# A change to a kernel

A Trainium2 kernel in raw Bass. Each change is traced through the code before it is run; then its result is given, and at the end why.

## The inputs

From the reference program:

~~~python
D_MODEL = 1024
BATCH = 1
SEQ = 512
DEPTH = 1
DEC_BATCH = 8
DEC_SEQ = 4
PAST_LEN = 1024
PAGE_SIZE = 128
HEAD_DIM = 64
NSA_WIDTH = 3 * D_MODEL // 4
NSA_HEADS = NSA_WIDTH // HEAD_DIM
NSA_GROUPS = 2
NSA_HPG = NSA_HEADS // NSA_GROUPS
CMP_LEN = 32
CMP_STRIDE = 16
CMP_HID = 64
SLC_BLOCK = 64
N_SELECT = 16
WINDOW = 512
Q_BLOCK = 64
FORCE_SCORE = 1e4
RWKV_WIDTH = 3 * D_MODEL // 4
RWKV_HEAD_DIM = 64
RWKV_HEADS = RWKV_WIDTH // RWKV_HEAD_DIM
DECAY_LORA = 64
ICL_LORA = 64
GATE_LORA = 128
RWKV_SPLITS = (RWKV_WIDTH, RWKV_WIDTH, RWKV_WIDTH, DECAY_LORA, ICL_LORA, GATE_LORA)
RWKV_PROJ = 3 * RWKV_WIDTH + DECAY_LORA + ICL_LORA + GATE_LORA
GN_EPS = 64e-5
MEM_TOKENS = 256
MEM_HEADS = 4
MEM_WIDTH = D_MODEL // 2
MEM_HEAD_DIM = MEM_WIDTH // MEM_HEADS
N_BRANCHES = 3
D_FF = ((-(-8 * D_MODEL // 3) + 255) // 256) * 256
NSA_KV_COLS = 3 * 2 * NSA_GROUPS * HEAD_DIM
RMS_EPS = 1e-6
kernel_name = 'nsa_rwkv7_memory_hybrid_step'
~~~

The reference program's inputs, by name, type and shape:

~~~text
x_prompt: float32 [1, 512, 1024]
x_sample: float32 [8, 4, 1024]
cache_cmp_k: float32 [1, 80, 128, 2, 64]
cache_cmp_v: float32 [1, 80, 128, 2, 64]
cache_slc_k: float32 [1, 80, 128, 2, 64]
cache_slc_v: float32 [1, 80, 128, 2, 64]
cache_win_k: float32 [1, 8, 512, 2, 64]
cache_win_v: float32 [1, 8, 512, 2, 64]
state_rwkv_shift: float32 [1, 8, 2560]
state_rwkv_wkv: float32 [1, 8, 12, 64, 64]
cache_mem_k: float32 [1, 8, 256, 4, 128]
cache_mem_v: float32 [1, 8, 256, 4, 128]
page_table: int32 [8, 8]
mem_prompt: float32 [1, 256, 1024]
attn_norm: float32 [1, 1024]
w_in: float32 [1, 1024, 7716]
cmp_pe_k: float32 [1, 32, 64]
cmp_w1_k: float32 [1, 2048, 64]
cmp_b1_k: float32 [1, 64]
cmp_w2_k: float32 [1, 64, 64]
cmp_pe_v: float32 [1, 32, 64]
cmp_w1_v: float32 [1, 2048, 64]
cmp_b1_v: float32 [1, 64]
cmp_w2_v: float32 [1, 64, 64]
rwkv_mu: float32 [1, 2560]
rwkv_w0: float32 [1, 768]
rwkv_w2: float32 [1, 64, 768]
rwkv_a0: float32 [1, 768]
rwkv_a2: float32 [1, 64, 768]
rwkv_g2: float32 [1, 128, 768]
rwkv_kk: float32 [1, 768]
rwkv_ka: float32 [1, 768]
rwkv_rk: float32 [1, 12, 64]
rwkv_ln_g: float32 [1, 768]
rwkv_ln_b: float32 [1, 768]
mem_norm: float32 [1, 1024]
w_mem_kv: float32 [1, 1024, 1024]
w_o_nsa: float32 [1, 768, 1024]
w_o_rwkv: float32 [1, 768, 1024]
w_o_mem: float32 [1, 512, 1024]
w_out: float32 [1, 1024, 1024]
ffn_norm: float32 [1, 1024]
w_gate: float32 [1, 1024, 2816]
w_up: float32 [1, 1024, 2816]
w_down: float32 [1, 2816, 1024]
final_norm: float32 [1024]
~~~

## The kernel

This version passes the check below. Parts that the changes do not touch are left out, as marked.

~~~python
import numpy as np
from contextlib import ExitStack
import concourse.bass as bass
from concourse import mybir
F32 = mybir.dt.float32
I32 = mybir.dt.int32
BF16 = mybir.dt.bfloat16
ALU = mybir.AluOpType
ACT = mybir.ActivationFunctionType
AX = mybir.AxisListType.X
P = 128
D = 1024
KT = D // P
TP, TS = 512, 32
T = TP + TS
HALF_T = T // 2
QT = TP // P
HD = 64
NG, HPG = 2, 6
NB, NQ = 8, 4
# ... lines 21 to 25 left out
CMP = 16
NC_P = TP // CMP - 1
NC_S = PAST // CMP - 1
PAIRS = 6
C = 64
NCH = TP // C
# ... lines 32 to 37 left out
T_Q, T_KV, T_MQ, N_IN = 0, 6, 12, 16
R_R, R_K, R_V, R_LORA, R_GD, N_RW = 0, 6, 12, 18, 19, 20
# ... lines 40 to 51 left out
SEG = {}
# ... lines 53 to 63 left out
def constants():
    c = np.zeros((P, N_CONST), np.float32)
    def put(name, a):
        lo, hi = SEG[name]
        a = np.asarray(a, np.float32)
        a = a.reshape(a.shape[0], -1)
        assert a.shape[1] == hi - lo, (name, a.shape)
        c[:a.shape[0], lo:hi] = a
    p = np.arange(P)[:, None]
    put("ident", np.eye(P))
    put("causal", np.where(np.arange(P)[None] <= p, 0, NEG))
    ends = np.arange(NC_P) * CMP + 2 * CMP - 1
    seen = ends[None, None] <= (np.arange(QT)[None, :, None] * P + p[:, :, None])
    put("cmpmask", np.where(seen, 0, NEG))
    put("cmp01", seen)
    row_b, row_q, row_real = p // 32, p % 4, (p % 32) < HPG * NQ
    tok = np.arange(TS)[None]
    new = [(tok // NQ == row_b + 4 * half) & (tok % NQ <= row_q) for half in range(2)]
    put("newmask", np.concatenate([np.where(m, 0, NEG) for m in new], 1))
    put("winfirst", np.where(np.arange(NQ)[None] >= row_q, 0, NEG))
    put("winnew", np.concatenate([np.where(m, 0, NEG) for m in new], 1))
    put("headsum", (p // HD) == (np.arange(P)[None] // HD))
    same = (row_b == row_b.T) & (row_q == row_q.T) & row_real & row_real.T
    put("samequery", same)
    put("blockno", np.tile(np.arange(1, 15), (P, 1)))
    def gram(n, allowed):
        s, t = np.arange(n)[:, None], np.arange(n)[None]
        strict, incl = allowed(s, t) & (s < t), allowed(s, t) & (s <= t)
        return np.block([[incl, strict], [incl, strict]])
    def tri(n, allowed, levels):
        t, s = np.arange(n)[:, None], np.arange(n)[None]
# ... lines 95 to 100 left out
    every = lambda s, t: (s >= 0) & (t >= 0)
    mine = lambda s, t: s // NQ == t // NQ
    put("gram_p", gram(C, every))
    put("tri_p", tri(C, every, (2, 4, 8, 16, 32)))
    put("x2t_p", np.tile(tri(C, every, (1,))[:C].T, (2, 1)))
# ... lines 106 to 112 stand in the diff
def tiles(w):
    k, m = w.shape
    return w.reshape(k // P, P, m // P, P).transpose(2, 1, 0, 3).reshape(m // P, P, k)
def layout(i):
    f = lambda n: np.asarray(i[n])
# ... lines 118 to 139 left out
    chunks = lambda n: f(n)[0].reshape(N_PHYS, PAGE // CMP, CMP, P).transpose(0, 3, 2, 1).reshape(N_PHYS, P, PAGE)
# ... lines 141 to 143 left out
    w1 = np.stack([f(f"cmp_w1_{n}")[0].reshape(2, CMP, HD, HD).transpose(2, 1, 0, 3) for n in "kv"], 1)
# ... lines 145 to 198 left out
def bc(ap, axis, n):
    a = ap.unsqueeze(axis)
    shape = list(a.shape)
    shape[axis] = n
    return a.to_broadcast(shape)
class Steps:
    def __init__(self, engine, sem):
        self.engine, self.sem, self.n = engine, sem, 0
# ... lines 207 to 210 left out
def program(nc, A):
    with ExitStack() as ctx:
# ... lines 213 to 216 left out
        acc = [ctx.enter_context(nc.psum_tensor(f"acc{n}", [P, 2, 512], F32)) for n in range(4)]
# ... lines 218 to 229 left out
        def region(start, *shape):
            if start is None:
                start = at[0]
            n = int(np.prod(shape))
            at[0] = start + n
            assert at[0] <= 35200, at[0]
            ap = work[:, KT * T + start:KT * T + start + n]
            names = "abcd"[:len(shape)]
            if len(shape) == 1:
                return ap
            return ap.rearrange(f"p ({' '.join(names)}) -> p {' '.join(names)}",
                                **dict(zip(names[1:], shape[1:])))
        def const(name, rows=P):
            lo, hi = SEG[name]
            return cst[0:rows, lo:hi]
        def v(name, k, n=1):
            return vec[:, VEC[name] + k:VEC[name] + k + n]
        ident = const("ident")
# ... lines 248 to 272 left out
        pe_cols = region(None, 2, 16)
        b1 = region(None, 1)
        w2 = region(None, HD)
        att1 = at[0]
        w1_rows = region(att1, 2, 16, HD)
# ... lines 278 to 283 left out
        pre_bias = small[:, 94:95]
# ... lines 285 to 324 left out
        R_BT = at[0]
# ... lines 326 to 331 left out
        shift9 = region(None, 20, NB)
        shift_now = region(None, 20, 1 + NB)
# ... lines 334 to 343 left out
        pend = const("pend").rearrange("p (a c) -> p a c", a=PAIRS)
# ... lines 345 to 347 left out
        xT = region(R_BT, KT, T)
# ... lines 349 to 357 left out
        rz = region(0, 2, N_RW * T)
        def r_z(feats, i, t0, n):
            return rz[feats, :, i * T + t0:i * T + t0 + n]
# ... lines 361 to 363 left out
        XX = region(None, 2, 2, PAIRS * C).rearrange("p q x (i c) -> p q x i c", c=C)
        X = lambda par, i: XX[:, par, 0, i, :]
        XT = lambda par, i: XX[:, par, 1, i, :]
        Y = region(None, PAIRS, C)
        w_tm = region(None, PAIRS, C)
# ... lines 369 to 379 stand in the diff
        ones = region(None, P)
        assert at[0] <= att0
        yT = region(smp0, PAIRS, T)
        G = 3 * T
        assert at[0] + 2 * G <= smp1
# ... lines 385 to 405 left out
        staged, tb_mm, tv_mm, bk_rows, v_rows, gram_mm, gram_out, xt_made, x_mm, x_out, y_mm, y_out = map(
            sem, ("staged", "tb_mm", "tv_mm", "bk_rows", "v_rows", "gram_mm", "gram_out", "xt_made", "x_mm", "x_out",
# ... lines 408 to 410 left out
        fill_mm, fill_out = sem("fill_mm"), sem("fill_out")
        ws_mm, ws_out, uvb_done, uvb_used, wkv_done = map(
            sem, ("ws_mm", "ws_out", "uvb_done", "uvb_used", "wkv_done"))
# ... lines 414 to 434 left out
        cp_mm, cp_done = sem("cp_mm"), sem("cp_done")
# ... lines 436 to 445 left out
        N_FILL = N_IN + 3 * KT
        PLAN, PLANNED = {}, [0]
        def plan(key, steps):
            PLAN[key] = (PLANNED[0], PLANNED[0] + steps)
            PLANNED[0] += steps
        def filled(key):
            assert PLAN[key][1] % (2 * KT) == 0
            return PLAN[key][1] // (2 * KT)
        plan(("lo", -1), 4)
        for i in range(PAIRS):
            plan(("lo", i), 6 if i else 2)
            plan(("kn", i), 6)
        for i in range(PAIRS):
            plan(("ex", i), 28 if i else 34)
        plan(("ex", PAIRS), 10)
        assert PLANNED[0] == 2 * KT * N_IN
# ... lines 462 to 476 stand in the diff
        def leveled(c):
            return 5 * c
        qm_out = nc.dram_tensor("query_features", (P, 10, T), F32, kind="Internal").ap()
        rwkv_out = nc.dram_tensor("rwkv_rows", (P, PAIRS, T), F32, kind="Internal").ap()
        gate_rows = nc.dram_tensor("gate_rows", (36, TS), F32, kind="Internal").ap()
        gates_out = nc.dram_tensor("branch_gates", (KT, P, 3, T), F32, kind="Internal").ap()
# ... lines 483 to 487 left out
        NPC = PAGE // CMP
# ... lines 489 to 491 left out
        def _(sp):
# ... lines 493 to 522 left out
                for n in range(NPG):
                    sp.dma_start(k_pages[K_BUF[p]][:, b, n].rearrange("p k c -> p (k c)"),
                                 A["pages"][bass.ds(ids[n], 1), :, 0:3, :].rearrange("a p k c -> p (a k c)"))\
                      .then_inc(k_in[K_BUF[p]], 16)
            def window_keys(p):
# ... lines 528 to 534 stand in the diff
                    page_keys(0, 0, pages_of(0, 0))
                    page_keys(0, 1, pages_of(0, 1))
                    window_keys(0)
                n = f - N_IN
                to = (qm_out[:, f] if f < T_KV else A["kvT"][f - T_KV] if f < T_MQ else
# ... lines 540 to 542 left out
                sp.wait_ge(fill_out, 2 * f + 2)
                sp.dma_start(to, fill_now[:, f % 2, :]).then_inc(spilled[f % 2], 16)
            for n in range(2):
                sp.wait_ge(spilled[n], 16 * N_FILL // 2)
# ... lines 547 to 594 left out
        def _(pool):
# ... lines 596 to 606 left out
            store(pool.dma_start(A["win_kT_out"][:, :, 0:WIN - NQ], A["win_kT"][:, :, NQ:WIN]))
            store(pool.dma_start(A["win_v_out"][:, 0:WIN - NQ, :], A["win_v"][:, NQ:WIN, :]))
# ... lines 609 to 612 left out
            even, odd = slice(0, HD), slice(HD, P)
# ... lines 614 to 632 left out
            pool.wait_ge(tv_mm, NCH)
            own(pool.memset(v_now[even, :, 0:TS], 0.0))
            own(pool.memset(v_now[odd, :, TS:2 * TS], 0.0))
            stage(NCH, TP, TS)
            pool.wait_ge(staged, NCH + 1)
# ... lines 638 to 644 stand in the diff
            pool.dma_start(qT, qm_out[:, 0:6]).then_inc(in_back, 16)
            pool.wait_ge(o_mm, NCH + 1)
            for g in range(2):
                pool.dma_start(w1[g * HD:(g + 1) * HD].rearrange("p a c h -> p a (c h)"), A["cmp_w1"]).then_inc(cmp_in, 16)
            pool.dma_start(pe_cols, A["cmp_pe"]).then_inc(cmp_in, 16)
            pool.dma_start(b1, A["cmp_b1"]).then_inc(cmp_in, 16)
            pool.dma_start(w2, A["cmp_w2"]).then_inc(cmp_in, 16)
            pool.wait_ge(gates_stored, 16)
            for g in range(NG):
                pool.dma_start(grep[g * HD:(g + 1) * HD].rearrange("p n t -> p (n t)"),
                               bc(gate_rows[g * 18:(g + 1) * 18].rearrange("n t -> (n t)"), 0, HD)).then_inc(cmp_in, 16)
            for i in range(PAIRS):
                pool.wait_ge(wkv_sum, i + 1)
                pool.tensor_tensor(S_out[:, i], S_out[:, i], bc(pend[:, i, NCH:], 2, C), ALU.mult).then_inc(wkv_done, 1)
            pool.wait_ge(wkv_done, PAIRS)
            pool.dma_start(w1_rows, A["cmp_w1_rows"]).then_inc(cmp_in, 16)
# ... lines 661 to 671 left out
            pool.tensor_copy(q_rows[:, :, 0:HPG * NQ].rearrange("p b (r q) -> p b r q", q=NQ),
                             qT[:, :, TP:T].rearrange("p r (b q) -> p b r q", q=NQ))
            pool.tensor_copy(new_k, in_all[:, T_SK:T_WK + 1:T_WK - T_SK, TP:T])
            pool.tensor_copy(new_mq, mqT[:, :, TP:T]).then_inc(sq_done, 1)
            pool.wait_ge(sq_done, 1)
            pool.dma_start(A["win_kT_out"][:, :, WIN - NQ:WIN].rearrange("b p q -> p b q"),
                           new_k[:, 1, :].rearrange("p (b q) -> p b q", q=NQ)).then_inc(wkv_stored, 16)
            for b in range(NB):
                pool.dma_start(A["win_v_out"][b, WIN - NQ:WIN, :], v_tm[b * NQ:(b + 1) * NQ, 1, QT, :])\
                    .then_inc(wkv_stored, 16)
            pool.wait_ge(wkv_stored, 16 * (NB + 3))
# ... lines 683 to 704 left out
            for n in range(2):
                pool.wait_ge(spilled[n], 16 * N_FILL // 2)
# ... lines 707 to 722 left out
        def _(pe):
# ... lines 724 to 728 left out
            def settle():
                pe.sem_inc(pe_passed, 1)
# ... lines 731 to 782 left out
            def fill(key):
                for at_ in range(*PLAN.get(key, (0, 0))):
                    f, step = divmod(at_, 2 * KT)
                    half, k = divmod(step, KT)
                    if step == 0:
                        fill_w[0] = weights(S_IN + f)
                    if k == 0 and f:
                        pe.wait_ge(fill_out, 2 * f + half - 1)
                    mm = pe.matmul(acc[3][:, half, 0:HALF_T], fill_w[0][:, k, :], hT[:, k, half * HALF_T:(half + 1) * HALF_T],
                                   start=k == 0, stop=k == KT - 1)
                    if step == KT - 1:
                        mm.then_inc(fill_mm, 1)
                    elif step == 2 * KT - 1:
                        mm.then_inc(slot_used, 1)
# ... lines 797 to 800 left out
            for i in range(PAIRS):
# ... lines 802 to 812 left out
                tokens(2, const("headsum"), k_sq[:, i % 2, :]).then_inc(kn_mm, 1)
                fill(("kn", i))
            for i in range(PAIRS):
# ... lines 816 to 821 left out
                tokens(2, const("headsum"), rk_r[:, i % 2, :]).then_inc(bo_mm, 1)
            fill(("ex", PAIRS))
            both = lambda n: acc[n][:].rearrange("p a c -> p (a c)")
            feats = (slice(0, HD), slice(HD, P))
            def heads(n):
                return slice(0, n), slice(n, 2 * n)
            def crossed():
                for e in range(2):
                    for k in range(3):
                        yield e, 0, k, k
                        yield 1 - e, 1, k, 3 + k
            def turn_bk(c, n):
                pe.wait_ge(staged, c + 1)
                if c:
                    pe.wait_ge(x_out, solved(c))
# ... lines 837 to 856 left out
            def solve_first(c, n):
                rows, par = heads(n), c % 2
# ... lines 859 to 867 left out
            def solve_y(c, n, l):
                rows, par = heads(n), c % 2
                pe.wait_ge(x_out, solved(c) + l + 1)
# ... lines 871 to 875 left out
            def solve_x(c, n, l, last):
                rows, par = heads(n), c % 2
# ... lines 878 to 888 left out
            def from_uv(c, n):
                rows, par = heads(n), c % 2
# ... lines 891 to 908 left out
            def out_u(c, n):
                rows, par = heads(n), c % 2
                pe.wait_ge(w_out, c + 1)
                pe.wait_ge(x_out, solved(min(c, NCH)) + (6 if c < NCH else 2))
# ... lines 913 to 917 left out
            def out_y(c, n):
                par = c % 2
                for e, s, k, i in crossed():
                    mm = pe.matmul(acc[2][feats[e], s, k * C:k * C + n], uv[0:2 * n, par, i, e, :],
                                   gram[0:2 * n, par, e, i, 0:n], start=False, stop=True, skip_group_check=True)
                mm.then_inc(o_mm, 1)
            def out_s(c):
# ... lines 925 to 927 left out
                settle()
                for e, s, k, i in crossed():
                    mm = pe.matmul(acc[1][feats[e], s, k * C:(k + 1) * C], bk_tm[:, par, i, e * HD:(e + 1) * HD],
# ... lines 931 to 934 left out
            for c in range(NCH + 1):
                n, t0, levels = (C, c * C, 5) if c < NCH else (TS, TP, 1)
                turn_bk(c, n)
                fill((c, 0))
# ... lines 939 to 941 left out
                fill((c, 1))
                grams(c, n, t0, 1)
                fill((c, 2))
# ... lines 945 to 947 left out
                fill((c, 3))
                solve_first(c, n)
                fill((c, 4))
                for l in range(levels):
# ... lines 952 to 954 left out
                    fill((c, 5 + 2 * l))
                    solve_x(c, n, l, l == levels - 1)
                    fill((c, 6 + 2 * l))
            par, rows = NCH % 2, heads(TS)
# ... lines 959 to 980 stand in the diff
            out_u(NCH, TS)
            fill((NCH, 9))
            pe.wait_ge(u_out, NCH + 1)
            pe.wait_ge(u_out_odd, NCH + 1)
            settle()
            out_y(NCH, TS)
            fill((NCH, 10))
            pe.wait_ge(yt_out, NCH + 1)
            tokens(0, const("headsum"), zT[:, 0, :]).then_inc(gn_mean, 1)
            def new_states(i):
# ... lines 991 to 993 left out
                settle()
                for e in range(2):
                    mm = pe.matmul(acc[1][feats[e], i % 2, :], bk_tm[0:2 * TS, par, i, e * HD:(e + 1) * HD],
# ... lines 997 to 1000 left out
            for i in range(PAIRS):
                if i < PAIRS - 1:
                    pe.wait_ge(gn_diff, i + 1)
                    tokens(0, const("headsum"), zT[:, i + 1, :]).then_inc(gn_mean, 1)
# ... lines 1005 to 1007 left out
                tokens(2, const("headsum"), gn_sqr[:, i % 2, :]).then_inc(gn_var, 1)
                if i + 2 < PAIRS:
                    new_states(i + 2)
                fill(("gn", i))
            pe.wait_ge(wkv_sum, PAIRS)
            for i in range(PAIRS):
# ... lines 1014 to 1016 left out
                fill(("gf", i))
            pe.wait_ge(gn_done, PAIRS)
            pe.wait_ge(in_back, 48)
            for n, tile in enumerate((T_SV, T_WV)):
                for t in range(QT + 1):
                    rows = P if t < QT else TS
                    mm = pe.transpose(acc[n][0:rows, t // QT, t % QT * P:t % QT * P + P],
# ... lines 1024 to 1036 stand in the diff
                                       w1[g * HD:(g + 1) * HD, kind, c, h * HD:(h + 1) * HD],
# ... lines 1038 to 1043 stand in the diff
                mm = pe.matmul(acc[2][g * HD:(g + 1) * HD, 0, 64:64 + NC_P], w2[0:HD, :], hid[0:HD, g, 0:NC_P],
                               start=True, stop=True)
            for e in range(2):
                for g in range(NG):
                    rows = slice(e * HD + g * 32, e * HD + g * 32 + NC_P)
                    mm = pe.matmul(acc[2][rows, 1, 64 + g * HD:64 + (g + 1) * HD], hid[HD:P, g, 0:NC_P], w2[HD:P, :],
                                   start=True, stop=True)
            mm.then_inc(cp_mm, 1)
            pe.wait_ge(in_back, 64)
            for h in range(MEM_H):
                for n in range(2):
# ... lines 1055 to 1060 stand in the diff
                if t:
                    pe.wait_ge(cs_shift, t)
                settle()
                o = acc[0][:, :, 0:HPG * NC_P].rearrange("p g (r n) -> p g r n", r=HPG)
                for g in range(NG):
                    pe.matmul(o[:, g], bf_ident, bc(bf_cmp[:, t * NC_P:(t + 1) * NC_P], 1, HPG), start=True, stop=False)
                for r in range(HPG):
                    for g in range(NG):
                        gs = slice(g * HD, (g + 1) * HD)
# ... lines 1070 to 1072 left out
                fill(("cmp", t, 0))
                pe.wait_ge(cs_prob, t + 1)
                for j in range(HPG // 2):
                    mm = pe.transpose(acc[2][:, t % 2, j * P:(j + 1) * P],
                                      c_prob[:, 2 * j:2 * j + 2].rearrange("p r g n -> p (r g n)"), ident)
                mm.then_inc(cs_turn, 1)
                fill(("cmp", t, 1))
# ... lines 1080 to 1082 left out
                settle()
                for e in range(2):
                    rows = slice(e * HD, (e + 1) * HD)
                    mm = pe.matmul(acc[1][:, e, 0:3 * P], vc[rows, :], c_probT[rows].rearrange("p j t -> p (j t)"),
                                   start=True, stop=True)
                mm.then_inc(cs_out, 1)
            def compress(p):
# ... lines 1090 to 1092 left out
                settle()
                for h in range(2):
                    for c in range(CMP):
                        for g, kind in QUARTERS:
                            mm = pe.matmul(acc[2][kind * HD:(kind + 1) * HD, g, A_CONV + 1 - h:A_CONV + 1 - h + P],
                                           w1[g * HD:(g + 1) * HD, kind, c, h * HD:(h + 1) * HD],
                                           k_pages[K_BUF[p]][g * HD:(g + 1) * HD, :, :, kind, c * NPC:(c + 1) * NPC],
                                           start=c == 0 and h == 0, stop=c == CMP - 1 and h == 1, skip_group_check=True)
# ... lines 1101 to 1131 left out
            def window_scores(p):
                if p:
                    pe.wait_ge(sw_done, p)
                else:
                    pe.wait_ge(fill_out, 2 * N_FILL)
# ... lines 1137 to 1262 left out
            def branch(h, s_, parts):
                for k, (r, slot, value) in enumerate(parts):
                    for g in range(NG):
                        for b in range(4):
                            rows = slice(b * 32, (b + 1) * 32)
                            mm = pe.matmul(acc[2][rows, h, (s_ * NG + g) * HD:(s_ * NG + g + 1) * HD], sprobT[r, g, slot, rows],
                                           value(b)[r, g * HD:(g + 1) * HD], start=s_ == 0 and g == 0, stop=k == len(parts) - 1,
                                           skip_group_check=True)
# ... lines 1271 to 1290 left out
            def memory_rows(h):
                pe.wait_ge(sq_done, h + 2)
                pe.wait_ge(mk_in[h], 64)
                for n in range(MEM_H):
                    for b in range(4):
                        rows = slice(b * 32, (b + 1) * 32)
# ... lines 1297 to 1304 left out
            def memory_values(h):
# ... lines 1306 to 1309 left out
                for n in range(2):
                    for b in range(4):
                        rows = slice(b * 32, (b + 1) * 32)
# ... lines 1313 to 1456 left out
        def _(act):
# ... lines 1458 to 1500 left out
            def evict(key, first=None, last=None):
                for h in [*range(*(x // KT for x in PLAN.get(key, (0, 0))))][first:last]:
                    f, half = h // 2, h % 2
                    if half:
                        act.wait_ge(slot_used, S_IN + f + 1)
                    else:
                        act.wait_ge(fill_mm, f + 1)
                        if f >= 2:
                            act.wait_ge(spilled[f % 2], f // 2 * 16)
                    scale = HD ** -0.5 if f < T_KV else P ** -0.5 if T_MQ <= f < N_IN else 1.0
                    act.activation(fill_now[:, f % 2, half * HALF_T:(half + 1) * HALF_T], acc[3][:, half, 0:HALF_T],
                                   ACT.Copy, scale=scale).then_inc(fill_out, 1)
# ... lines 1513 to 1547 left out
            halves = lambda a, w: a[:, :, 0:3 * w].rearrange("p s (k c) -> p s k c", c=w)
            def x_copy(c, n, l, first):
                act.wait_ge(x_mm, solved(c) + l + 1)
                act.activation(XX[0:2 * n, c % 2, first:, :, 0:n],
                               acc[0][0:2 * n, first:, 0:PAIRS * C].rearrange("p x (i c) -> p x i c", c=C)[:, :, :, 0:n], ACT.Copy)\
                   .then_inc(x_out, 1)
            def u_odd(c, n):
                act.wait_ge(u_mm, c + 1)
                act.activation(uv[n:2 * n, c % 2, :, 1, :].rearrange("p (s k) c -> p s k c", k=3),
                               halves(acc[1][n:2 * n], C), ACT.Copy).then_inc(u_out_odd, 1)
            def y_copy(c, n, t0):
                act.wait_ge(o_mm, c + 1)
                act.activation(zT[:, :, t0:t0 + n].rearrange("p (s k) t -> p s k t", k=3),
                               halves(acc[2][:], C)[:, :, :, 0:n], ACT.Copy).then_inc(yt_out, 1)
            for c in range(NCH + 1):
# ... lines 1563 to 1568 left out
                evict((c, 1))
                evict((c, 2))
# ... lines 1571 to 1577 left out
                evict((c, 3))
                x_copy(c, n, 0, 0)
                evict((c, 4))
                for l in range(levels):
                    if c and l == 0:
                        y_copy(c - 1, C, t0 - C)
                    evict((c, 5 + 2 * l))
                    x_copy(c, n, l + 1, int(l == levels - 1))
                    evict((c, 6 + 2 * l))
            evict((NCH, 7))
            evict((NCH, 8))
            u_odd(NCH, TS)
            evict((NCH, 9))
            y_copy(NCH, TS, TP)
            evict((NCH, 10))
# ... lines 1593 to 1599 left out
            for i in range(PAIRS):
                act.activation(bonusT[:, i, :], bonusT[:, i, :], ACT.Identity, bias=v("lnb", i)).then_inc(gn_bonus, 1)
                if i < PAIRS - 1:
                    gn_square(i + 1)
                act.wait_ge(gn_var, i + 1)
                act.activation(h2(gn_inverse[:, i, :]), acc[2][:, :, 0:HALF_T], ACT.Ln, bias=stat[:, 21:22]).then_inc(gn_log, 1)
                evict(("gn", i))
            act.wait_ge(gn_log, PAIRS)
            for i in range(PAIRS):
# ... lines 1609 to 1618 stand in the diff
                    act.wait_ge(cs_turn, t)
                act.activation(c_prob.rearrange("p r g n -> p g r n")[:, :, :, 0:NC_P], c_shift, ACT.Exp).then_inc(cs_exp, 1)
                evict(("cmp", t, 0))
                evict(("cmp", t, 1))
                act.wait_ge(cs_out, t + 1)
                act.activation(onsaT[:, :, t * P:(t + 1) * P].rearrange("p (j e) t -> p e j t", e=2),
                               acc[1][:, :, 0:3 * P].rearrange("p e (j t) -> p e j t", j=3), ACT.Copy).then_inc(cs_o, 1)
            def pair_evict(p):
                h, r = p // 2, slice(p % 2 * HD, p % 2 * HD + HD)
                act.wait_ge(su_mm, p + 1)
                act.activation(hid_s, acc[2][:, :, A_CONV + 1:A_CONV + 1 + P].rearrange("p g (b n) -> p g b n", b=2)[:, :, :, 0:NC_S],
                               ACT.Gelu_apprx_tanh, bias=pre_bias).then_inc(sh_done, 1)
# ... lines 1631 to 1641 left out
            def att_exp(u):
# ... lines 1643 to 1647 left out
                for g in range(NG):
                    ins = act.activation(probs[u % 3][:, g, 0:w], acc[u % 2][:, g, 0:w], ACT.Exp,
                                         bias=small[:, c + g:c + g + 1], accum_out=small[:, c + 2 + g:c + 3 + g])
# ... lines 1651 to 1657 left out
            def memory_exp(t):
# ... lines 1659 to 1662 left out
                for h in range(MEM_H):
                    ins = act.activation(m_probs[t % 2][:, h, :],
                                         acc[t % 2][:, h // 2, h % 2 * MEM_T:(h % 2 + 1) * MEM_T], ACT.Exp,
                                         bias=small[:, d + h:d + h + 1], accum_out=small[:, d + 4 + h:d + 5 + h])
                ins.then_inc(ma_exp, 1)
            for u in range(N_ATT + 2):
# ... lines 1669 to 1672 left out
                if u == N_ATT:
                    for n in range(2):
                        act.wait_ge(spilled[n], 16 * N_FILL // 2)
# ... lines 1676 to 1688 left out
            def branch_exp(h, x, c0, c1):
                act.wait_ge(sx_max, 3 * h + x + 1)
                for g in range(NG):
                    at_ = 16 * h + 2 * x + g
                    ins = act.activation(scores[:, h, g, c0:c1], scores[:, h, g, c0:c1], ACT.Exp,
                                         bias=small[:, at_:at_ + 1], accum_out=small[:, at_ + 8:at_ + 9])
# ... lines 1695 to 1773 left out
        def _(dve):
# ... lines 1775 to 1780 left out
            dve.tensor_scalar(mu1, v("mu", 0, N_RW), -1.0, 1.0, ALU.mult, ALU.add).then_inc(means, 1)
            dve.tensor_scalar(ka1, v("ka", 0, PAIRS), -1.0, 1.0, ALU.mult, ALU.add).then_inc(means, 1)
# ... lines 1783 to 1809 left out
            dve.tensor_tensor(rwT[:, :, TP:T:NQ], rwT[:, :, TP:T:NQ], shift9, ALU.add).then_inc(mixed, 1)
# ... lines 1811 to 1848 left out
            halves = lambda a, w: a[:, :, 0:3 * w].rearrange("p s (k c) -> p s k c", c=w)
            split = lambda a: a.rearrange("p (s k) c -> p s k c", k=3)
            def gram_half(c, n, s, kind):
# ... lines 1852 to 1855 left out
                dve.tensor_tensor(gram[0:2 * n, c % 2, :, 3 * s:3 * s + 3, 0:2 * n],
                                  halves(acc[0][0:2 * n], P)[:, :, :, 0:2 * n],
                                  bc(bc(cst[0:2 * n, sg:sg + 2 * n], 1, 3), 1, 2), ALU.mult).then_inc(gram_out, 1)
            def x_first(c, n, kind):
                sx, rows = SEG["x2t_" + kind][0], (slice(0, n), slice(n, 2 * n))
                dve.wait_ge(gram_out, 2 * c + 2)
                for e, r in enumerate(rows):
                    a = gram[r, c % 2, e, :, n:2 * n]
                    ins = dve.tensor_tensor(a, a, bc(ident[r, r], 1, PAIRS), ALU.add)
                own(ins)
                for e, r in enumerate(rows):
                    ins = dve.tensor_tensor(XX[r, c % 2, 1, :, 0:n], gram[r, c % 2, e, :, n:2 * n],
                                            bc(cst[r, sx:sx + n], 1, PAIRS), ALU.mult)
                ins.then_inc(xt_made, 1)
            def y_mask(c, n, l, kind):
                st = SEG["tri_" + kind][0] + l * n
                dve.wait_ge(y_mm, leveled(c) + l + 1)
                dve.tensor_tensor(split(Y[0:2 * n, :, 0:n]), halves(acc[0][0:2 * n], C)[:, :, :, 0:n],
                                  bc(bc(cst[0:2 * n, st:st + n], 1, 3), 1, 2), ALU.mult).then_inc(y_out, 1)
            def w_copy(c, n):
                dve.wait_ge(w_mm, c + 1)
                dve.tensor_copy(split(w_tm[0:2 * n]), halves(acc[1][0:2 * n], C)).then_inc(w_out, 1)
            def u_even(c, n):
                dve.wait_ge(u_mm, c + 1)
                dve.tensor_copy(uv[0:n, c % 2, :, 0, :].rearrange("p (s k) c -> p s k c", k=3), halves(acc[1][0:n], C))\
                   .then_inc(u_out, 1)
            def s_next(c):
                dve.wait_ge(s_mm, c + 1)
                own(dve.tensor_tensor(split(S), halves(acc[1][:], C), split(S), ALU.add))
                dve.tensor_tensor(S, S, bc(pend[:, :, c], 2, C), ALU.mult).then_inc(s_out, 1)
            for c in range(NCH + 1):
                n, kind, levels = (C, "p", 5) if c < NCH else (TS, "s", 1)
                gram_half(c, n, 0, kind)
                if c:
                    w_copy(c - 1, C)
                gram_half(c, n, 1, kind)
                x_first(c, n, kind)
                if c:
                    u_even(c - 1, C)
                for l in range(levels):
# ... lines 1896 to 1903 stand in the diff
            dve.wait_ge(u_out_odd, NCH + 1)
            def uv_split(i):
                if i >= 2:
                    dve.wait_ge(uvb_used, i - 1)
                for e in range(2):
                    ins = dve.tensor_tensor(uv_b[0:2 * TS, i % 2, e], bc(uv[0:2 * TS, NCH % 2, i, e, :], 1, NB),
                                            bc(const("umask", 2 * TS), 2, C), ALU.mult)
                ins.then_inc(uvb_done, 1)
            def gn_difference(i):
                dve.wait_ge(gn_mean, i + 1)
                dve.scalar_tensor_tensor(h2(zT[:, i, :]), acc[0][:, :, 0:HALF_T], -1.0 / HD, h2(zT[:, i, :]),
                                         ALU.mult, ALU.add).then_inc(gn_diff, 1)
# ... lines 1916 to 1918 left out
            for i in range(PAIRS):
                dve.wait_ge(uvb_used, i + 1)
                dve.tensor_tensor(S_out[:, i], acc[1][:, i % 2, :].rearrange("p (b c) -> p b c", b=NB),
                                  S_s[:, :, i, :], ALU.add).then_inc(wkv_sum, 1)
# ... lines 1923 to 1927 left out
            for i in range(PAIRS):
# ... lines 1929 to 1932 left out
                own(dve.scalar_tensor_tensor(y, y, v("lng", i), bonusT[:, i, :], ALU.mult, ALU.add))
# ... lines 1934 to 1938 left out
            dve.tensor_copy(bf_ident, ident)
            dve.tensor_copy(bf_cmp, const("cmpmask"))
            dve.tensor_copy(bf_causal, const("causal")).then_inc(rows_done, 1)
            dve.wait_ge(rows_mm, 1)
            for n in range(2):
                dve.tensor_copy(v_tm[:, n, 0:QT, :].rearrange("p t c -> p (t c)"), acc[n][:, 0, :])
                ins = dve.tensor_copy(v_tm[0:TS, n, QT, :], acc[n][0:TS, 1, 0:P])
# ... lines 1946 to 1952 stand in the diff
                for g in range(NG):
                    rows, cols = slice(e * HD + g * 32, e * HD + g * 32 + NC_P), slice(g * HD, (g + 1) * HD)
                    ins = dve.tensor_copy(vc[rows, cols], acc[2][rows, 1, 64 + g * HD:64 + (g + 1) * HD])
            ins.then_inc(cp_done, 1)
# ... lines 1957 to 1960 left out
            for t in range(QT):
# ... lines 1962 to 1964 left out
                first_seen = const("cmp01")[:, t * NC_P:t * NC_P + 1]
                own(dve.tensor_reduce(per_head(0), s4, AX, ALU.max, negate=True))
                dve.tensor_tensor(c_shift, s4, bc(per_head(0), 3, NC_P), ALU.add).then_inc(cs_shift, 1)
                dve.wait_ge(cs_exp, t + 1)
                own(dve.tensor_reduce(per_head(12), shown, AX, ALU.add))
# ... lines 1970 to 1973 left out
                dve.tensor_tensor(shown, shown, bc(per_head(24), 3, NC_P), ALU.mult).then_inc(cs_prob, 1)
# ... lines 1975 to 1978 left out
            def pair_copy(p):
                h, r = p // 2, slice(p % 2 * HD, p % 2 * HD + HD)
# ... lines 1981 to 1987 left out
            def att_max(u):
# ... lines 1989 to 1991 left out
                dve.tensor_reduce(small[:, c:c + 2], acc[u % 2][:, :, 0:(t + 1) * P], AX, ALU.max, negate=True)\
# ... lines 1993 to 2004 left out
            def att_out(r):
                dve.wait_ge(at_pv, 2 * QT * (r + 1))
                dve.tensor_tensor(onsaT[:, r, 0:TP], acc[3][:, r % 2, :], onsaT[:, r, 0:TP], ALU.add).then_inc(at_o, 1)
# ... lines 2008 to 2036 left out
            def branch_max(h):
                sc, mx = scores[:, h], small[:, 16 * h:16 * h + 6]
                dve.wait_ge(sb_done, 2 * h + 2)
                dve.tensor_reduce(mx[:, 0:2], sc[:, :, C0:C0 + NC_S], AX, ALU.max, negate=True).then_inc(sx_max, 1)
# ... lines 2041 to 2046 left out
                dve.tensor_reduce(mx[:, 2:4], sc[:, :, W0:WN0 + TS], AX, ALU.max, negate=True).then_inc(sx_max, 1)
                dve.wait_ge(sx_exp, 3 * h + 1)
                own(dve.reciprocal(pick, small[:, 16 * h + 8:16 * h + 10]))
                dve.tensor_tensor(imp[:, :, 0:NC_S], sc[:, :, C0:C0 + NC_S], bc(pick, 2, NC_S), ALU.mult).then_inc(si_in, 1)
# ... lines 2051 to 2074 left out
            def scale_out(h):
# ... lines 2076 to 2081 left out
                dve.tensor_tensor(o_rows[:, h], acc[2][:, h, 0:6 * HD].rearrange("p (s d) -> p s d", d=HD),
                                  bc(inv, 2, HD), ALU.mult).then_inc(so_done, 1)
            def combine(h):
# ... lines 2085 to 2096 left out
                dve.tensor_tensor(onsaT[:, :, TP + h * 16:TP + (h + 1) * 16].rearrange("p r (b q) -> p b r q", q=NQ),
                                  f3(0), f3(2), ALU.add).then_inc(sf_done, 1)
# ... lines 2099 to 2150 left out
            def add(j, columns=slice(0, 2)):
                x = h2(x1T[:, j, :])[:, columns, :]
                dve.tensor_tensor(x, acc[j % 2][:, columns, 0:HALF_T], x, ALU.add).then_inc(x1_added, 1)
# ... lines 2154 to 2207 left out
~~~

## The check

Each version is built for the chip and then run in the instruction-level simulator with its race detector on. The run must end, and the outputs must be finite and agree with the reference within bounds. A version can fail by a data race, a semaphore race, a deadlock, NaN or inf, wrong values, a read of memory that it has not written, or a refusal by the build. The simulator fills memory that was never written with NaN and refuses most reads of bytes that still belong to an earlier tile.

## Change 1, to the kernel above

~~~diff
--- before.py
+++ after.py
@@ -106,7 +106,7 @@
     put("gram_s", gram(TS, mine))
     put("tri_s", tri(TS, mine, (2,)))
     put("x2t_s", np.tile(tri(TS, mine, (1,))[:TS].T, (2, 1)))
-    put("umask", ((np.arange(2 * TS)[:, None] % TS) // NQ) == np.arange(NB)[None])
+    put("umask", ((p % TS) // NQ) == np.arange(NB)[None])
     t = np.arange(T)
     put("reset", np.tile(np.where(t < TP, t % C != 0, (t - TP) % NQ != 0), (P, 1)))
     return c
@@ -369,11 +369,12 @@
         bk_tm = region(None, 2, PAIRS, P)
         uv = region(None, 2, PAIRS, 2 * C).rearrange("p q i (e c) -> p q i e c", e=2)
         S = region(None, PAIRS, C)
-        wT_s = region(None, PAIRS, TS)
+        w_s = region(None, PAIRS, C)
         assert at[0] <= 32800
         S_s = region(R_V * T, NB, PAIRS, C)
         S_out = region(scan0, PAIRS, NB, C)
         assert at[0] <= smp1 + 7168
+        w_all = region(R_BT, 2, NB, C)
         uv_b = region(R_BT, 2, 2, NB * C).rearrange("p q e (b c) -> p q e b c", b=NB)
         mT = region(3072, KT, T)
         prod = region(None, T)
@@ -462,15 +463,21 @@
         for c in range(NCH):
             for r, n in {0: 1, 2: 2, 3: 3, 4: 2, 5: 1, 6: 2, 7: 1, 8: 2, 9: 1, 10: 2, 11: 1, 12: 2, 13: 1, 14: 1}.items():
                 plan((c, r), n)
-        for r, n in {0: 2, 2: 2, 3: 4, 4: 2, 6: 4, 7: 4, 8: 4, 9: 4, 10: 6}.items():
+        for r, n in {0: 2, 2: 2, 3: 4, 4: 2, 6: 4, 7: 8, 8: 4, 9: 3, 10: 3}.items():
             plan((NCH, r), n)
         for i in range(PAIRS):
             plan(("gn", i), 4)
         for i in range(PAIRS):
             plan(("gf", i), 4)
+        for n in range(4):
+            plan(("bias", n), 1)
+        for c in range(CMP):
+            plan(("conv", c), 1)
+        plan(("gelu", 0), 4)
+        plan(("rows", 0), 4)
         for t in range(QT):
-            plan(("cmp", t, 0), 16)
-            plan(("cmp", t, 1), 16)
+            plan(("cmp", t, 0), 13)
+            plan(("cmp", t, 1), 12)
         assert PLANNED[0] == 2 * KT * N_FILL
         def solved(c):
             return 6 * c
@@ -528,7 +535,7 @@
                 for b in range(2):
                     sp.dma_start(k_win[K_BUF[p]][:, b, :], A["win_kT"][2 * p + b]).then_inc(k_in[K_BUF[p]], 16)
             for f in range(N_FILL):
-                if f == N_FILL - 7:
+                if f == N_FILL - 5:
                     sp.wait_ge(consts_in, 48)
                     sp.wait_ge(cp_mm, 2)
                     sp.wait_ge(wkv_stored, 32)
@@ -638,7 +645,7 @@
             pool.dma_start(S_s, A["state_in"]).then_inc(rw_in, 16)
             pool.wait_ge(s_out, NCH)
             pool.dma_start(A["wkv_p"], S).then_inc(wkv_stored, 16)
-            pool.wait_ge(ws_mm, 1)
+            pool.wait_ge(ws_mm, PAIRS)
             for n in range(2):
                 pool.wait_ge(spilled[n], 16 * N_IN // 2)
             pool.dma_start(kvT, A["kvT"].rearrange("n p t -> p n t")).then_inc(in_back, 16)
@@ -959,22 +966,28 @@
             pe.wait_ge(rw_in, 64)
             pe.wait_ge(s_out, NCH)
             pe.wait_ge(yt_out, NCH)
+            pe.wait_ge(x_out, solved(NCH) + 2)
+            settle()
+            for i in range(PAIRS):
+                if i >= 4:
+                    pe.wait_ge(ws_out, i - 3)
+                for e in range(2):
+                    for x in range(2):
+                        toks = slice(e * HD + x * TS, e * HD + (x + 1) * TS)
+                        mm = pe.matmul(acc[i % 4 // 2][toks, i % 2, :], rz[feats[e], x, i * T + TP:(i + 1) * T],
+                                       S_s[feats[e], :, i, :], start=True, stop=True)
+                mm.then_inc(ws_mm, 1)
+            fill((NCH, 7))
+            pe.wait_ge(ws_out, PAIRS)
             settle()
             for e, s, k, i in crossed():
-                y_w = acc[2][feats[e], s, k * C:(k + 1) * C].rearrange("p (w t) -> p w t", w=2)
-                for b in range(NB):
-                    mm = pe.matmul(y_w[:, :, b * NQ:(b + 1) * NQ], S_s[feats[e], b, i, :],
-                                   r_z(feats[e], i, TP + b * NQ, NQ), start=k == 0 and b == 0, stop=False,
-                                   skip_group_check=True)
-            mm.then_inc(ws_mm, 1)
-            fill((NCH, 7))
-            pe.wait_ge(ws_out, 1)
-            settle()
-            for e, s, k, i in crossed():
-                mm = pe.matmul(acc[1][rows[1 - e], s, k * C:(k + 1) * C], wT_s[feats[e], i, :], ident[feats[e], feats[e]],
+                r_rows, z_rows = slice(e * HD, e * HD + TS), slice(e * HD + TS, (e + 1) * HD)
+                pe.matmul(acc[1][rows[1 - e], s, k * C:(k + 1) * C], ident[z_rows, z_rows], w_s[z_rows, i, :],
+                          start=k == 0, stop=False, skip_group_check=True)
+                mm = pe.matmul(acc[2][feats[e], s, k * C:k * C + TS], w_s[r_rows, i, :], ident[r_rows, r_rows],
                                start=k == 0, stop=False, skip_group_check=True)
             mm.then_inc(ws_mm, 1)
-            pe.wait_ge(ws_mm, 2)
+            pe.wait_ge(ws_mm, PAIRS + 1)
             settle()
             from_uv(NCH, TS)
             fill((NCH, 8))
@@ -1024,13 +1037,17 @@
                                       in_all[:, tile, t * P:t * P + rows], ident)
             mm.then_inc(rows_mm, 1)
             pe.wait_ge(cmp_in, 128)
-            pe.wait_ge(fill_out, 2 * filled(("gf", PAIRS - 1)))
             for n in range(16):
                 for kind in range(2):
-                    mm = pe.matmul(acc[3][kind * HD:(kind + 1) * HD, 1, 0:1], w1_rows[:, kind, n, :], pe_cols[:, kind, n:n + 1],
-                                   start=n == 0, stop=n == 15)
+                    mm = pe.matmul(acc[0][kind * HD:(kind + 1) * HD, 1, 2 * P:2 * P + 1], w1_rows[:, kind, n, :],
+                                   pe_cols[:, kind, n:n + 1], start=n == 0, stop=n == 15, skip_group_check=True)
+                if n % 4 == 3 and n < 15:
+                    fill(("bias", n // 4))
             mm.then_inc(cp_mm, 1)
+            fill(("bias", 3))
             for c in range(CMP):
+                if c:
+                    fill(("conv", c - 1))
                 for h in range(2):
                     for g, kind in QUARTERS:
                         mm = pe.matmul(acc[2][kind * HD:(kind + 1) * HD, g, 0:NC_P],
@@ -1038,6 +1055,8 @@
                                        in_all[g * HD:(g + 1) * HD, (T_CK, T_CV)[kind], h * CMP + c:TP - (1 - h) * CMP:CMP],
                                        start=c == 0 and h == 0, stop=c == CMP - 1 and h == 1)
             mm.then_inc(cp_mm, 1)
+            fill(("conv", CMP - 1))
+            fill(("gelu", 0))
             pe.wait_ge(cp_done, 2)
             settle()
             for g in range(NG):
@@ -1055,6 +1074,7 @@
                     mm = pe.transpose(acc[0][:, h // 2, (h % 2 * 2 + n) * P:(h % 2 * 2 + n + 1) * P],
                                       mem_tm[:, n, h * P:(h + 1) * P], ident)
             mm.then_inc(rows_mm, 1)
+            fill(("rows", 0))
             pe.wait_ge(rows_done, 4)
             pe.wait_ge(cp_done, 4)
             for t in range(QT):
@@ -1609,10 +1629,16 @@
                 act.activation(gn_inverse[:, i, :], gn_inverse[:, i, :], ACT.Exp, scale=-0.5).then_inc(gn_inv, 1)
             for i in range(PAIRS):
                 evict(("gf", i))
+            for n in range(4):
+                evict(("bias", n))
+            for c in range(CMP):
+                evict(("conv", c))
             act.wait_ge(cp_mm, 2)
             act.wait_ge(cp_done, 1)
             act.wait_ge(y_stored, 16 * (PAIRS + 1))
             act.activation(hid[:, :, 0:NC_P], acc[2][:, :, 0:NC_P], ACT.Gelu_apprx_tanh, bias=pre_bias).then_inc(cp_done, 1)
+            evict(("gelu", 0))
+            evict(("rows", 0))
             for t in range(QT):
                 act.wait_ge(cs_shift, t + 1)
                 if t:
@@ -1896,8 +1922,12 @@
                     y_mask(c, n, l, kind)
                     if c and l == 0:
                         s_next(c - 1)
-            dve.wait_ge(ws_mm, 1)
-            dve.tensor_copy(split(wT_s), halves(acc[2][:], C)[:, :, :, TS:2 * TS]).then_inc(ws_out, 1)
+            for i in range(PAIRS):
+                dve.wait_ge(ws_mm, i + 1)
+                own(dve.tensor_tensor(w_all[:, i % 2], acc[i % 4 // 2][:, i % 2, :].rearrange("p (b c) -> p b c", b=NB),
+                                      bc(const("umask"), 2, C), ALU.mult))
+                dve.tensor_reduce(w_s[:, i, :], w_all[:, i % 2].rearrange("p b c -> p c b"), AX, ALU.add).then_inc(ws_out, 1)
+            dve.wait_ge(ws_out, PAIRS)
             w_copy(NCH, TS)
             u_even(NCH, TS)
             dve.wait_ge(u_out, NCH + 1)
@@ -1946,7 +1976,7 @@
             ins.then_inc(rows_done, 2)
             dve.wait_ge(cp_mm, 1)
             dve.wait_ge(cmp_in, 128)
-            dve.tensor_tensor(pre_bias, acc[3][:, 1, 0:1], b1, ALU.add).then_inc(cp_done, 1)
+            dve.tensor_tensor(pre_bias, acc[0][:, 1, 2 * P:2 * P + 1], b1, ALU.add).then_inc(cp_done, 1)
             dve.wait_ge(cp_mm, 3)
             dve.tensor_copy(kcT[:, 0:NC_P], acc[2][:, 0, 64:64 + NC_P]).then_inc(cp_done, 1)
             for e in range(2):
~~~

### Trace

1. The hunks, in order.
- `umask`: 128 rows instead of 64, same pattern `(p % TS) // NQ`.
- Regions: `wT_s` (192) becomes `w_s` (384); new `w_all` at `R_BT`, 1024 elements, aliasing `uv_b`.
- Plan: fill steps moved; new keys `bias`, `conv`, `gelu`, `rows`.
- SP: page loads at `f == N_FILL - 5`.
- Pool: waits `ws_mm >= PAIRS`.
- PE sample state: new matmuls into `acc[0]`, `acc[1]`; a second group into `acc[1]`, `acc[2]`; semaphores `ws_mm`, `ws_out`, `x_out`.
- PE bias: moved from `acc[3]` to `acc[0][:, 1, 256]`, the `fill_out` wait removed; fills interleaved.
- ACT: matching evicts.
- DVE: mask and reduce into `w_s`; `pre_bias` read from `acc[0]`.

2. Plan total. N_FILL = 16 + 24 = 40, so 640 steps, 256 before the chunks. Chunks: 22 × 8 = 176. The NCH row: old 2+2+4+2+4+4+4+4+6 = 32, new 2+2+4+2+4+8+4+3+3 = 32. gn and gf: 48. New tail: 4+16+4+4+4×25 = 128, equal to the old 4×32. Total 256+176+32+48+128 = 640; the assert holds.

3. Evicts against fills. `evict` covers halves `start//8` to `end//8`, so a half is evicted under the key in which its last step lies. The tail starts at 512 (f = 32). bias: 512..516; conv: 516..532; gelu to 536; rows to 540; cmp to 640. Half 64 (steps 512..519) is evicted at conv 3, half 65 at conv 11, half 66 at gelu, half 67 at cmp(0,0). At step 528 (f = 33, half 0) PE waits `fill_out >= 65`, met after half 64's evict. At step 536, in `rows`, it waits `fill_out >= 66`, half 65, evicted at conv 11. ACT reaches both without needing `cp_mm >= 2`, so no cycle on this pair.

4. SP gate. At f = 35 SP waits `cp_mm >= 2`, after having spilled f ≤ 34. `cp_mm` reaches 2 at step 531, inside f = 33, needing only `fill_out >= 65`; half 64 (f = 32) needs `spilled[0] >= 256`, spills up to f = 30, issued long before the gate. Spilling f = 34 needs `fill_out >= 70`, step 560, inside cmp(0,1) (553..565); ACT then needs `y_stored`, `cs_shift`. The lines that increment `y_stored` and load weights are left out. With the old gate at f = 33, `cp_mm >= 2` would also be reachable; the later gate only removes constraints from the fill. The page loads wait on `k_in` readers after the cmp loop, which SP reaches once step 560 is done.

5. New state matmuls. lhsT `rz[feats[e], x, i*T+TP:(i+1)*T]` is 64×32; rhs `S_s[feats[e], :, i, :]` is 64 × (8×64) = 512 columns, one bank. Output partitions start at 0, 32, 64, 96: legal column tiles, row tile 0 or 64. Banks: i = 0 `acc[0][:,0]`, 1 `acc[0][:,1]`, 2 `acc[1][:,0]`, 3 `acc[1][:,1]`, 4 and 5 reuse `acc[0]`. Do e = 0 and e = 1, different row tiles, write one bank together? They do, on different quadrants (0,1 against 2,3). The Trainium skill, "PSUM — Partial Sum Buffer", measured that collision for one bank × quadrant, and different quadrants running clean; it also quotes AWS saying row tiles cannot share a bank at once. In the code elsewhere `crossed()` alternates e across banks s, which suggests the author kept row tiles on separate banks. The bias matmuls and `compress` send g to separate banks as well. This is a possible bank conflict.

6. Earlier users of those banks. `acc[0]` was last read by `x_copy(NCH, ..)` and `y_mask`; `pe.wait_ge(x_out, solved(NCH) + 2)` = 50 covers the final x_copy, which follows solve_x and so y_mask. `acc[1]`: `s_out >= NCH` covers `s_next`. `u_odd(NCH-1)` on ACT precedes `y_copy`, covered by `yt_out >= NCH` through later waits. i = 4 waits `ws_out >= 1`: the reduce of i = 0, after its owned read of `acc[0][:,0]`. i = 5 waits 2. Closed.

7. `w_all` double buffer on DVE. Trip i writes `w_all[:, i%2]`, owned, then reduces. Trip i+2 overwrites it; the reduce of trip i is a read followed by the owned write of trip i+1 in between, whose wait precedes trip i+2. `dve.wait_ge(ws_out, PAIRS)` orders all reduces before `uv_split` writes `uv_b`. Who used `R_BT` before? Lines 326–331 are left out; the name suggests `bT`, an operand staged for chunk NCH before `turn_bk` on PE. `ws_mm >= 1` follows `turn_bk` and its `staged` wait in PE order. Closed.

8. Second group. For (e, s): first matmul row tile at `z_rows` (32 or 96), output `acc[1][rows[1-e], s]`, rows = 0:32 or 32:64; second row tile 0 or 64 into `acc[2][feats[e], s]`. `crossed()` yields (0,0,k), (1,1,k), then (1,0,k), (0,1,k). Bank `acc[1][:,0]` gets row tile 32 on quadrant 1, then row tile 96 on quadrant 0: the same pattern as the old code with e changing in one bank on different quadrants. So step 5's pattern of two row tiles, one bank, disjoint quadrants occurs already at the e switch, though with a matmul between; the quadrant rule closes it, with residual doubt. Values: rows x = 0 give r·S as [t, v], transposed by identity into `acc[2]` columns 0:32; rows x = 1 give the w rows, moved to `rows[1-e]`. Both match the old layout. `start=k == 0` clears per bank × quadrant before later columns; `out_y` then accumulates. `acc[1]` banks were read by DVE for i = 2, 3, covered by `ws_out >= 6`. `ws_mm` ends at 7, matching `PAIRS + 1`. Pool's `ws_mm >= 6` covers the last reads of `rz` and `S_s` before `kvT` loads.

9. Bias in `acc[0][:, 1, 256]`. The bank's previous content: transposes for n = 0, t = QT write `acc[0][0:32, 1, 0:128]`, then `rows_mm` increments. DVE, after `dve.wait_ge(rows_mm, 1)`, reads `acc[0][0:TS, 1, 0:P]` into `v_tm`. PE, right after the increment, waits only `cmp_in >= 128` and writes `acc[0][0:64, 1, 256]` (kind 0), quadrant 0 of that same bank. No wait on `rows_done` stands between `mm.then_inc(rows_mm, 1)` and the bias matmuls. The Trainium skill, "PSUM — Partial Sum Buffer", states that a TensorE write and a VectorE read in one bank × quadrant collide even at disjoint columns. The old target, `acc[3]`, was guarded by the removed `fill_out` wait. The hunk prints the whole stretch, so the two accesses are unordered. `skip_group_check=True` concerns accumulation flags, not ordering.

10. Later users. The memory transposes into `acc[0][:, 1]` follow `cp_done >= 2`, which includes the `pre_bias` read. `start=n == 0` clears bits only; the `v_tm` data stays.

11. Weighing. Plan, semaphores and values trace correctly. The step 5 row-tile pattern is a possible, earlier conflict; step 9 is an unordered PE write against a DVE read in bank `acc[0][:,1]`, quadrant 0, with bytes disjoint. Whether the detector flags it depends on bank-level tracking or overlap in time; 32 matmuls spread with fills overlap the DVE copies likely. Both are of one kind: the forecast is a PSUM bank conflict.

Verdict before the run: it fails with a data race (chance of passing: 42 in 100).

### Result

The version failed with a data race.

~~~text
PsumBankConflict: PSUM bank conflict (core 0): DVE READ(acc0) and the earlier PE WRITE(acc0) both use PSUM bank 1, partitions 0-31, and nothing orders them: the earlier instruction is PE instruction #3508 and engine DVE is only synchronized with PE instructions through #3474.
Prior Instruction I-6479 :  PE Matmult out=[dt.float32@acc0_set+768:[[1024, 64], [1, 1]]] in=[dt.float32@sb_work_set+32431:[[39552, 128], [1, 1]], dt.float32@sb_work_set+33473:[[39552, 128], [1, 64]]] start_tensor_calc=False stop_tensor_calc=True tile_size=(128, 64) tile_position=(0, 0) 
Current Instruction I-12409 : DVE TensorCopy out=[dt.float32@sb_work_set+13568:[[39552, 32], [1, 128]]] in=[dt.float32@acc0_set+512:[[1024, 32], [1, 128]]] 
~~~

## Trying a fix

Step 9 found this. The earlier PE write to `acc0` at +768 is the bias column in bank 1; the DVE read at +512, 32 partitions by 128, is the second `v_tm` copy. PE needs `rows_done` at 3, which DVE's increments of 1 and 2 supply after that copy.

~~~diff
--- before.py
+++ after.py
@@ -1038,4 +1038,5 @@
             mm.then_inc(rows_mm, 1)
             pe.wait_ge(cmp_in, 128)
+            pe.wait_ge(rows_done, 3)
             for n in range(16):
                 for kind in range(2):
~~~

From PE the copies behind count 3 need only `rows_mm` at 1 and earlier signals, which PE has already raised, so the wait closes no cycle. The fourth count likely follows the memory transposes, later in PE order. The bias column then follows every `v_tm` read, and `cp_done` guards its own reader. The main risk is a hidden fault in the moved fills or in the page loads at f = 35, whose guards are partly left out. Chance of passing: 82 in 100.

The patched version passed the check.

The pass confirms that ordering the bias group after DVE's `v_tm` copies cures the fault; the patched version was not run on a chip. The new layout and the moved fills stay. Given up is the overlap of the bias group with these copies, those of `acc[1]` included; an increment right after the n = 0 copies would be narrower. "`cp_done` guards its own reader" is wrong: the reader waits on `cp_mm`, and `cp_done` guards later writes. The fourth count of `rows_done` was guessed from left-out lines.

## Why change 1 failed

The rule comes from the message and from the Trainium skill, "PSUM — Partial Sum Buffer": two engines on one bank × quadrant must be ordered, even at disjoint columns. In the passing kernel the bias matmuls wrote `acc[3]`, behind a `fill_out` wait, and DVE's `v_tm` copies did not touch that bank.

A chip would be harmed when the accesses overlap: `PSUM_COLLISION`, and mostly wrong data read.

The trace in hindsight. Step 9 decided it, naming both accesses, the bank and the missing order.

Some side statements are false, and none of them bears on the fault. Step 4 puts the page loads after the cmp loop; `fill_out >= 70` is reached inside its first trip, in cmp(0,1). It also says the loads wait on `k_in` readers; the printed gate waits on `consts_in`, `cp_mm` and `wkv_stored`, and any further wait would stand in left-out lines. Step 5 says the bias matmuls send g to separate banks; they have no g and write both values of `kind` into the one bank `acc[0][:, 1]`. It is the conv matmuls and `compress` that select the bank by g. Step 5 also applies to two row tiles the clean runs on different quadrants, which that page gives for two different engines; step 8 leans on the same reading. Step 8 puts one matmul between the two row tiles in `acc[1][:, 0]`; the new loop issues two matmuls per trip, so three stand between. Step 8 also says `ws_mm >= 6` covers the last reads of `S_s`; DVE reads `S_s[:, :, i, :]` later, in the add into `S_out[:, i]` behind `uvb_used`.

The row-tile pattern that steps 5 and 8 doubt stands unchanged in the patched version, so the checker accepts it; that says nothing of a chip. Step 11's doubt is settled: the message goes by bank, partitions and missing order, not by overlap in time. Steps 4, 6 and 7 rested on left-out lines, and step 7 on a guess about `R_BT`.

To carry over. When a matmul output moves to spare columns of another PSUM bank, list every ScalarE or VectorE access to that bank and quadrant near that point, and find the semaphore that orders each against the new write; disjoint columns do not protect it.
